# A change to a kernel

A Trainium2 kernel in Tile. Each change is traced through the code before it is run; then its result is given, and at the end why.

## The inputs

From the reference program:

~~~python
D_MODEL = 2048
BATCH = 1
SEQ = 256
DEPTH = 1
CHUNK = 64
D_MIX = D_MODEL
FOX_HEAD_DIM = 128
FOX_WIDTH = D_MIX // 2
FOX_HEADS = FOX_WIDTH // FOX_HEAD_DIM
Q_BLOCK = 128
MLSTM_HEAD_DIM = 256
MLSTM_WIDTH = D_MIX - FOX_WIDTH
MLSTM_HEADS = MLSTM_WIDTH // MLSTM_HEAD_DIM
CONV_K = 4
PEER_HEADS = 8
N_KEYS = 128
N_EXPERTS = N_KEYS * N_KEYS
PEER_TOPK = 16
PEER_QDIM = 256
PEER_TOKEN_BLOCK = 128
RMS_EPS = 1e-6
N_MOD = 6
kernel_name = "hybrid_fox_mlstm_peer_block"
_drawn_inputs = setup_inputs
def setup_inputs(seed: int = 0) -> dict:
    key = jax.random.key(seed)
    ks = jax.random.split(key, 24)
    n = jax.random.normal
    L = DEPTH
    in_cols = 3 * FOX_WIDTH + FOX_HEADS + 4 * MLSTM_WIDTH + 2 * MLSTM_HEADS
    return {
        "x": n(ks[0], (BATCH, SEQ, D_MODEL), jnp.float32),
        "c": n(ks[1], (BATCH, D_MODEL), jnp.float32),
        "w_ada": n(ks[2], (L, D_MODEL, N_MOD * D_MODEL), jnp.float32) * (0.5 * D_MODEL ** -0.5),
        "b_ada": n(ks[3], (L, N_MOD * D_MODEL), jnp.float32) * 0.02,
        "norm1_gain": 1.0 + 0.02 * n(ks[4], (L, D_MODEL), jnp.float32),
        "norm2_gain": 1.0 + 0.02 * n(ks[5], (L, D_MODEL), jnp.float32),
        "w_in": n(ks[6], (L, D_MODEL, in_cols), jnp.float32) * D_MODEL ** -0.5,
        "fox_f_bias": 3.0 + 0.1 * n(ks[7], (L, FOX_HEADS), jnp.float32),
        "fox_q_gain": 1.0 + 0.02 * n(ks[8], (L, FOX_HEAD_DIM), jnp.float32),
        "fox_k_gain": 1.0 + 0.02 * n(ks[9], (L, FOX_HEAD_DIM), jnp.float32),
        "mlstm_conv_w": n(ks[10], (L, CONV_K, 2 * MLSTM_WIDTH), jnp.float32) * CONV_K ** -0.5,
        "mlstm_conv_b": 0.02 * n(ks[11], (L, 2 * MLSTM_WIDTH), jnp.float32),
        "mlstm_i_bias": -1.0 + 0.1 * n(ks[12], (L, MLSTM_HEADS), jnp.float32),
        "mlstm_f_bias": 3.0 + 0.1 * n(ks[13], (L, MLSTM_HEADS), jnp.float32),
        "mlstm_head_gain": 1.0 + 0.02 * n(ks[14], (L, MLSTM_WIDTH), jnp.float32),
        "w_out": n(ks[15], (L, D_MIX, D_MODEL), jnp.float32) * D_MIX ** -0.5,
        "peer_w_query": n(ks[16], (L, D_MODEL, PEER_HEADS * PEER_QDIM), jnp.float32) * D_MODEL ** -0.5,
        "peer_sub_keys_1": n(ks[17], (L, N_KEYS, PEER_QDIM // 2), jnp.float32) * (PEER_QDIM // 2) ** -0.5,
        "peer_sub_keys_2": n(ks[18], (L, N_KEYS, PEER_QDIM // 2), jnp.float32) * (PEER_QDIM // 2) ** -0.5,
        "peer_expert_down": n(ks[19], (L, N_EXPERTS, D_MODEL), jnp.float32) * D_MODEL ** -0.5,
        "peer_expert_up": n(ks[20], (L, N_EXPERTS, D_MODEL), jnp.float32) * PEER_HEADS ** -0.5,
    }
def setup_inputs(seed=0):
    import zlib
    import numpy as np
    out = dict(_drawn_inputs(seed))
    spreads = {}
    factors = {'b_ada': 3.353,
     'norm1_gain': 8.0,
     'norm2_gain': 6.42,
     'fox_f_bias': 8.0,
     'fox_q_gain': 8.0,
     'fox_k_gain': 8.0,
     'mlstm_conv_b': 200.0,
     'mlstm_i_bias': 200.0,
     'mlstm_f_bias': 64.0,
     'mlstm_head_gain': 200.0,
     'mlstm_conv_w': 8.0}
    for name, (base, spread) in spreads.items():
        noise = np.random.default_rng([zlib.crc32(name.encode()), seed]).standard_normal(out[name].shape)
        drawn = base * np.exp(spread * noise) if base else spread * noise
        out[name] = __import__('jax').numpy.asarray(drawn.astype(out[name].dtype))
    for name, factor in factors.items():
        out[name] = (out[name] * factor).astype(out[name].dtype)
    return out
~~~

## The kernel

This version passes the check below. Parts that the changes do not touch are left out, as marked.

~~~python
from contextlib import ExitStack
import concourse.bass as bass
import concourse.tile as tile
from concourse import mybir
from concourse._compat import with_exitstack
F32 = mybir.dt.float32
F32R = mybir.dt.float32r
BF16 = mybir.dt.bfloat16
I32 = mybir.dt.int32
U32 = mybir.dt.uint32
AF = mybir.ActivationFunctionType
ALU = mybir.AluOpType
AX = mybir.AxisListType
PSUM = bass.MemoryType.PSUM
DRAM = bass.MemoryType.DRAM
P = 128
D = 2048
KD = D // P
T = 256
NT = T // P
EPS = 1e-6
NEG = -3.0e38
# ... lines 23 to 25 left out
FOX_H = 8
ML_H = 4
PEER_H = 8
TOPK = 16
R_F, R_B, R_I = 0, 32, 64
NNORM = 2 * FOX_H
GROUPS = (2, 4, 4, 4, 2)
LOOK = 7
MSTEP = (4, 5, 7, 9)
FSTEP = (12, 13, 15, 16, 17, 18, 19, 20)
GATES_AT = (3, 5, 7)
RATES = (0.5, 1.5, 1.2, 1.5, 0.8)
SPARE = 6
KU = 12
FY = D - KU * P
P_WEIGHTS, P_MIXERS, P_NORM = 300, 300, 200
@with_exitstack
def hybrid_block(ctx: ExitStack, tc: tile.TileContext, x, c, wada, cst, shp, wst, wg, wmv, wfv,
                 wmo, wout, wq, down, up, upr, out):
    nc = tc.nc
    const = ctx.enter_context(tc.tile_pool(name="const", bufs=1))
    ring = ctx.enter_context(tc.tile_pool(name="ring", bufs=4))
    small = ctx.enter_context(tc.tile_pool(name="small", bufs=2))
    psum = ctx.enter_context(tc.tile_pool(name="psum", bufs=4, space=PSUM))
    dram = ctx.enter_context(tc.tile_pool(name="dram", bufs=1, space=DRAM))
    def bank(shape, tag="ps"):
        return psum.tile(shape, F32, tag=tag, name=tag)
    def load(src, shape):
        t = ring.tile(shape, F32, tag="raw", name="raw")
        nc.sync.dma_start(t, src)
        return t
    def split(src, hi, lo):
        nc.scalar.activation(hi, src, AF.Copy)
        nc.vector.tensor_tensor(lo, src, hi.bitcast(F32), op=ALU.subtract)
    def weights(src, shape, pri=P_WEIGHTS, raw=None, hi=None, lo=None):
        if raw is None:
            raw = load(src, shape)
        if hi is None:
            hi = ring.tile(shape, F32R, tag="hi", name="whi", bufs=2)
            lo = ring.tile(shape, F32R, tag="lo", name="wlo", bufs=2)
        with tc.high_priority(offset=pri):
            i = nc.scalar.activation(hi, raw, AF.Copy)
            if pin[0]:
                tc.keep_in_program_order(i)
                pin[0] = False
            nc.vector.tensor_tensor(lo, raw, hi.bitcast(F32), op=ALU.subtract)
        return hi, lo
    pending = []
    credit = [0.0]
    rate = [0.0]
    spare = [False]
    pin = [False]
    def some_ada():
        credit[0] += rate[0]
        while pending and credit[0] >= 1:
            credit[0] -= 1
            ada(*pending.pop(0))
    ones = const.tile([P, P], F32, name="ones")
    nc.vector.memset(ones, 1.0)
    mod = const.tile([P, 6 * KD], F32, name="mod")
    xt = const.tile([P, KD, T], F32, name="xt")
    hh = const.tile([P, KD, T], F32R, tag="hh", name="hh")
    hl = const.tile([P, KD, T], F32R, tag="hl", name="hl")
    pa = tc.tile_pool(name="pa", bufs=1)
    pool_a = pa.__enter__()
    cb = const.tile([P, D], F32, name="cb")
    sq = [ring.tile([P, 8, T], F32, tag=tag, name="sq", bufs=2) for tag in ("hi", "lo")]
# ... lines 93 to 96 left out
    cs = const.tile([P, C_END], F32, name="cs")
    nc.sync.dma_start(cs, cst)
    sh = const.tile([P, 2 * P], F32, name="sh")
    nc.sync.dma_start(sh, shp[:, 0:2 * P])
    ident = sh[:, 0:P]
    iota = sh[:, P:2 * P]
    identb = const.tile([P, P], BF16, name="identb")
    nc.vector.tensor_copy(identb, ident)
    maskb = const.tile([P, P], BF16, name="maskb")
    eps = const.tile([P, 1], F32, name="eps")
    nc.vector.memset(eps, EPS)
    one = const.tile([P, 1], F32, name="one")
    nc.vector.memset(one, 1.0)
    wide = const.tile([P, 2 * NNORM], F32, name="wide")
    nc.vector.memset(wide, 0.0)
    nc.vector.memset(wide[:, NNORM:NNORM + 1], 1.0)
    nid = const.tile([P, FOX_H], F32R, name="nid")
    nc.vector.tensor_scalar(nid, ident[:, 0:FOX_H], -1.0, None, op0=ALU.mult)
    identw = const.tile([P, P], F32R, name="identw")
    nc.vector.tensor_copy(identw, ident)
    identr = identw[:NNORM, 0:NNORM]
    sel = const.tile([P, ML_H], F32R, name="sel")
    nc.vector.tensor_tensor(sel, ident[:, R_I:R_I + ML_H], ident[:, R_B:R_B + ML_H], op=ALU.subtract)
    qgain = const.tile([P, 1], F32, name="qgain")
    nc.vector.tensor_scalar(qgain, cs[:, C_FQ:C_FQ + 1], float(P) ** -0.5, None, op0=ALU.mult)
    mask = pool_a.tile([P, P], F32, tag="w", name="mask", bufs=2)
    nc.sync.dma_start(mask, shp[:, 2 * P:3 * P])
    nc.vector.tensor_copy(maskb, mask)
    for i in range(4):
        bc = bank([P, 512])
        nc.tensor.matmul(bc, ones[0:1], crow[:, i * 512:(i + 1) * 512], start=True, stop=True)
        nc.scalar.activation(cb[:, i * 512:(i + 1) * 512], bc, AF.Silu)
    def early(m, k):
        t = pool_a.tile([P, D], F32, tag="x8", name="early", bufs=8)
        nc.sync.dma_start(t, wada[m, k])
        return t
    def ada(m, k, raw=None):
        last = m > SCALE1 and k == KD - 1
        if raw is None:
            raw = early(m, k) if spare[0] else load(wada[m, k], [P, D])
        col = m * KD + k
        nc.vector.scalar_tensor_tensor(raw, raw, 1.0, cb, op0=ALU.mult, op1=ALU.mult,
                                       accum_out=mod[:, col:col + 1])
        if last:
            cols = slice(m * KD, (m + 1) * KD)
            bias = cs[:, C_ADA + m * KD:C_ADA + (m + 1) * KD]
            nc.vector.tensor_tensor(mod[:, cols], mod[:, cols], bias, op=ALU.add)
            if m == SCALE2:
                nc.vector.scalar_tensor_tensor(mod[:, cols], mod[:, cols], 1.0, cs[:, C_N2:C_N2 + KD],
                                               op0=ALU.add, op1=ALU.mult)
    def x8(name, dt=F32):
        return pool_a.tile([P, 8, T], dt, tag="x8", name=name, bufs=8)
    def rinv(ms):
        rt = small.tile([P, NT], F32, tag="rt", name="rt")
        nc.scalar.activation(rt, ms, AF.Sqrt, bias=eps, scale=1.0 / D)
        nc.vector.reciprocal(rt, rt)
        row = bank([P, T], "at")
        for t in range(NT):
            nc.tensor.matmul(row[:, t * P:(t + 1) * P], rt[:, t:t + 1].to_broadcast([P, P]), ident,
                             start=True, stop=True)
        return row
# ... lines 158 to 171 left out
    def fetch(j):
        kind, a, b = plan[j]
        if kind == "a":
            issued[j] = (early(SHIFT1, a), early(SCALE1, a))
        else:
            issued[j] = load(wst[a, b], [P, 2, 1024])
    def run_ahead(i, look):
        cost = 0
        for j in range(i, len(plan)):
            cost += 2 if plan[j][0] == "a" else 1
            if cost > look:
                break
            if j >= issue[0]:
                fetch(j)
                issue[0] = j + 1
    def ahead_done(i):
        return all(kind == "w" for kind, *_ in plan[i:])
    def norm(sums):
        for n in (2, 1):
            nc.vector.tensor_tensor(sums[:, 0:n], sums[:, 0:n], sums[:, n:2 * n], op=ALU.add)
        ms = bank([P, T], "at")
        nc.tensor.matmul(ms, ones, sums[:, 0], start=True, stop=True)
        r = pool_a.tile([P, T], F32, tag="h", name="r", bufs=2)
        nc.scalar.activation(r, ms, AF.Sqrt, bias=eps, scale=1.0 / D)
        nc.vector.reciprocal(r, r)
        return r
# ... lines 198 to 208 left out
    def first_mod(k, tiles):
# ... lines 210 to 213 left out
        sc = small.tile([P, 2], F32, tag="sc", name="sc", bufs=4)
# ... lines 215 to 222 left out
    dst = [None] * 4
    part = [None]
    def columns(n, kp, raw):
        k0 = max(sum(GROUPS[:i]) for i in range(len(GROUPS)) if sum(GROUPS[:i]) <= 2 * kp)
        k1 = min(sum(GROUPS[:i + 1]) for i in range(len(GROUPS)) if sum(GROUPS[:i + 1]) > 2 * kp)
# ... lines 228 to 267 left out
    mq, mk, fq, fk = dst
    def gemm_p(src, rh, rl, w=None):
        wh, wl = w or weights(src, [P, KD, P])
        some_ada()
        o = bank([P, T])
        for k in range(KD):
            nc.tensor.matmul(o, wh[:, k], rh(k), start=(k == 0), stop=False)
            nc.tensor.matmul(o, wh[:, k], rl(k), start=False, stop=False)
            nc.tensor.matmul(o, wl[:, k], rh(k), start=False, stop=(k == KD - 1))
        return o
    def h_hi(k):
        return hh[:, k]
    def h_lo(k):
        return hl[:, k]
    def gemm_t(src, dst, ch):
        o = [bank([P, 512]) for _ in range(NT)]
        for kq in range(4):
# ... lines 285 to 297 left out
    gp = gemm_p(wg, h_hi, h_lo)
    pre = xt[:, 2]
    nc.scalar.activation(pre, gp, AF.Identity, bias=cs[:, C_GB:C_GB + 1])
    ls = xt[:, 3]
    nc.scalar.activation(ls, pre, AF.Abs)
    nc.scalar.activation(ls, ls, AF.Exp, scale=-1.0)
    nc.scalar.activation(ls, ls, AF.Ln, bias=one)
# ... lines 305 to 314 left out
    zs = [pool_a.tile([P, T], F32R, name=f"z{i}") for i in range(2)]
    split(z, *zs)
    def conv(b):
        x1 = (mq if b < 8 else mk)[:, b % 8]
        acc = pool_a.tile([P, T], F32, tag="h", name="cacc", bufs=2)
        w = [cs[:, C_CW + 4 * b + j:C_CW + 4 * b + j + 1] for j in range(4)]
        nc.scalar.activation(acc, x1, AF.Identity, bias=cs[:, C_CB + b:C_CB + b + 1], scale=w[3])
        for j in (2, 1, 0):
            d = 3 - j
            nc.vector.scalar_tensor_tensor(acc[:, d:], x1[:, :T - d], w[j], acc[:, d:], op0=ALU.mult,
                                           op1=ALU.add)
        nc.scalar.activation(x1, acc, AF.Silu)
    def normalisers(squares, count, size):
# ... lines 328 to 335 left out
        nc.scalar.activation(rn, ps, AF.Sqrt, bias=eps[:NNORM], scale=1.0 / size)
        nc.vector.reciprocal(rn, rn)
        rs = [pool_a.tile([NNORM, T], F32R, tag=f"r{i}", name=f"r{i}", bufs=2) for i in range(2)]
        split(rn, *rs)
        yield rs
    def squared(src):
        sq = pool_a.tile([P, T], F32, tag="fsq", name="fsq", bufs=2)
        nc.scalar.activation(sq, src, AF.Square)
        return sq
    def norm_row(rn, j):
        o = bank([P, T], "at")
        for i in range(2):
            nc.tensor.matmul(o, identr[:, j:j + 1].to_broadcast([NNORM, P]), rn[i], start=(i == 0), stop=(i == 1))
        return o
    def transposed(w):
        tp = bank([P, 3, P], "at")
        nc.tensor.transpose(tp[:, 0], w[:, 0, 0:P], ident)
        nc.tensor.transpose(tp[:, 1], w[:, 1, 0:P], ident)
        nc.tensor.transpose(tp[:, 2], w[:, 1, P:T], ident)
        wt = pool_a.tile([P, 3, P], F32, bufs=3, tag="wt", name="wt")
        nc.scalar.activation(wt, tp, AF.Copy)
        return wt
    def weighted(o, v, wt):
        nc.tensor.matmul(o, v[0], wt[:, 0:2], start=True, stop=False, skip_group_check=True)
        nc.tensor.matmul(o[:, P:T], v[1], wt[:, 2], start=False, stop=True, skip_group_check=True)
    def mlstm(h):
        w = pool_a.tile([P, NT, T], F32, bufs=2, tag="w", name="w")
        for t in range(NT):
# ... lines 364 to 370 left out
            mm = small.tile([P, 4], F32, tag="mm", name="mm", bufs=4)
# ... lines 372 to 394 left out
    def mlstm_norm():
        rn = next(mnorm)
        for h in range(ML_H):
            rb = norm_row(rn, h)
            for j in range(2):
                b = 2 * h + j
                nc.vector.scalar_tensor_tensor(mq[:, b], rb, cs[:, C_HG + b:C_HG + b + 1], mq[:, b],
                                               op0=ALU.mult, op1=ALU.mult)
    mv = pool_a.tile([P, NT, 1024], F32, tag="x8", name="mv", bufs=8)
    fv = pool_a.tile([P, NT, 1024], F32, tag="x8", name="fv", bufs=8)
    cath = [None, None]
    catl = [None, None]
    def fox(h):
        w = pool_a.tile([P, NT, T], F32, bufs=2, tag="w", name="w")
        for t in range(NT):
# ... lines 410 to 418 left out
            mm = small.tile([P, 4], F32, tag="mm", name="mm", bufs=4)
# ... lines 420 to 431 left out
    def fox_norm(h):
        if h == 0:
            rn_fox.append(next(fnorm))
        for d, j, gain in ((fq, h, qgain), (fk, FOX_H + h, cs[:, C_FK:C_FK + 1])):
            rb = norm_row(rn_fox[0], j)
            nc.vector.scalar_tensor_tensor(d[:, h], rb, gain, d[:, h], op0=ALU.mult, op1=ALU.mult)
    rn_fox = []
    def gemm_o():
        cath[1], catl[1] = x8("mh", F32R), x8("ml", F32R)
        gate = []
        for b in range(8):
# ... lines 443 to 445 left out
            if b in GATES_AT:
                for b in gate:
                    e = xt[:, 6 + b % 2]
                    nc.scalar.activation(e, xt[:, 8 + b], AF.Sigmoid)
                    nc.vector.tensor_tensor(mq[:, b], mq[:, b], e, op=ALU.mult)
                    split(mq[:, b], cath[1][:, b], catl[1][:, b])
                gate = []
            yield
    def steps():
        for ch in range(2):
            yield from gemm_t(wmv, mv, ch)
        for ch in range(2):
            yield from gemm_t(wfv, fv, ch)
        yield from gemm_o()
    def mlstm_head(h):
        mlstm(h)
        next(mnorm)
        next(mnorm)
    todo = {i: [] for i in range(24)}
    for h in range(ML_H):
        todo[h] += [(conv, b) for b in (2 * h, 2 * h + 1, 8 + 2 * h, 9 + 2 * h)] + [(next, fnorm)] * 4
        todo[MSTEP[h]].append((mlstm_head, h))
    todo[MSTEP[3] + 1].append((mlstm_norm,))
    for h in range(FOX_H):
        todo[FSTEP[h] - 5].append((fox_norm, h))
        todo[FSTEP[h]].append((fox, h))
    cath[0], catl[0] = x8("fh", F32R), x8("fl", F32R)
    for i, _ in enumerate(steps()):
        rate[0] = RATES[1 + i // 8]
        spare[0] = i < SPARE
        with tc.high_priority(offset=P_MIXERS):
            for f, *a in todo[i]:
                f(*a)
    rate[0] = RATES[4]
    for i in range(2):
        nc.sync.dma_start(xt[:, i * 8:(i + 1) * 8], x[:, i * 8:(i + 1) * 8])
    def add_squares(sums, src, first):
        sq = pool_a.tile([P, T], F32, tag="fsq", name="fsq", bufs=2)
        nc.scalar.activation(sums if first else sq, src, AF.Square)
        if not first:
            nc.vector.tensor_tensor(sums, sums, sq, op=ALU.add)
    sums = pool_a.tile([P, T], F32, tag="h", name="sums", bufs=2)
    for b in range(KD):
        o = gemm_p(wout[b], lambda k: cath[k // 8][:, k % 8], lambda k: catl[k // 8][:, k % 8])
        g = mod[:, GATE1 * KD + b:GATE1 * KD + b + 1]
        with tc.high_priority(offset=P_NORM):
            nc.vector.scalar_tensor_tensor(xt[:, b], o, g, xt[:, b], op0=ALU.mult, op1=ALU.add)
            add_squares(sums, xt[:, b], b == 0)
        if b == KD - 4:
            table = small.tile([P, 1], F32, tag="rt", name="table")
            nc.scalar.activation(table, sums[:, 0:1], AF.Sqrt)
            qw = [x8("qh", F32R), x8("ql", F32R)]
            qw = weights(wq[0], [P, KD, P], hi=qw[0].rearrange("p a (b c) -> p (a b) c", c=P),
                         lo=qw[1].rearrange("p a (b c) -> p (a b) c", c=P))
    while pending:
        ada(*pending.pop(0))
    qw = [qw, weights(wq[1], [P, KD, P])]
    xn = [x8("xn"), x8("xn")]
    with tc.high_priority(offset=P_NORM):
        ms = bank([P, NT], "at")
        for t in range(NT):
            nc.tensor.matmul(ms[:, t:t + 1], sums[:, t * P:(t + 1) * P], ones[:, 0:1], start=True, stop=True)
        r = rinv(ms)
        for k in range(KD):
            a = mod[:, SCALE2 * KD + k:SCALE2 * KD + k + 1]
            sh2 = mod[:, SHIFT2 * KD + k:SHIFT2 * KD + k + 1]
            nc.vector.scalar_tensor_tensor(xn[k // 8][:, k % 8], xt[:, k], a, r, op0=ALU.mult, op1=ALU.mult)
            nc.scalar.activation(hh[:, k], xn[k // 8][:, k % 8], AF.Identity, bias=sh2)
        pin[0] = True
        qw.append(weights(wq[2], [P, KD, P], 0))
        for k in range(KD):
            sh2 = mod[:, SHIFT2 * KD + k:SHIFT2 * KD + k + 1]
            nc.vector.scalar_tensor_tensor(hl[:, k], xn[k // 8][:, k % 8], sh2, hh[:, k].bitcast(F32),
                                           op0=ALU.add, op1=ALU.subtract)
    qo = [bank([P, T]) for _ in range(2)]
    for o, (wh, wl) in zip(qo, qw[:2]):
        for k in range(KD):
            nc.tensor.matmul(o, wh[:, k], hh[:, k], start=(k == 0), stop=False)
        for k in range(KD):
            nc.tensor.matmul(o, wl[:, k], hh[:, k], start=False, stop=False)
    for o, (wh, wl) in zip(qo, qw[:2]):
        for k in range(KD):
            nc.tensor.matmul(o, wh[:, k], hl[:, k], start=False, stop=(k == KD - 1))
    pa.__exit__(None, None, None)
    pb = ctx.enter_context(tc.tile_pool(name="pb", bufs=2))
    pk_cm = tc.tile_pool(name="pk", bufs=2)
    pk = pk_cm.__enter__()
    ht = [pb.tile([P, D], F32, name=f"ht{t}", bufs=1) for t in range(NT)]
    def by_tokens(t, j):
        tp = bank([P, 4, P], "at")
        ts = slice(t * P, (t + 1) * P)
        for i in range(4):
            nc.tensor.matmul(tp[:, i], hh[:, 4 * j + i, ts], identw, start=True, stop=False)
            nc.tensor.matmul(tp[:, i], hl[:, 4 * j + i, ts], identw, start=False, stop=True)
        nc.scalar.activation(ht[t][:, j * 512:(j + 1) * 512], tp.rearrange("p i t -> p (i t)"), AF.Copy)
    tasks = []
    HK = PEER_H * TOPK
    def run_task():
        if tasks:
            f, *a = tasks.pop(0)
            f(*a)
    def top16(src, vals, idx, n):
        nc.vector.max(out=vals[:, 0:8], in_=src)
        nc.vector.max_index(out=idx[:, 0:8], in_max=vals[:, 0:8], in_values=src)
        scr = pk.tile([P, n], F32, tag="tk", name="tk")
        nc.vector.match_replace(out=scr, in_to_replace=vals[:, 0:8], in_values=src, imm_value=NEG)
        nc.vector.max(out=vals[:, 8:16], in_=scr)
        nc.vector.max_index(out=idx[:, 8:16], in_max=vals[:, 8:16], in_values=scr)
    ki = [pk.tile([P, PEER_H, 2, TOPK], F32, bufs=1, name=f"ki{t}") for t in range(NT)]
    vs = [pk.tile([P, PEER_H, TOPK], F32, bufs=1, name=f"vs{t}") for t in range(NT)]
    pos = [pk.tile([P, PEER_H, TOPK], U32, bufs=1, name=f"pos{t}") for t in range(NT)]
    NC = TOPK + (TOPK - 1) * 8
    def keys(h, t, ss):
        v = pk.tile([P, 2, TOPK], F32, tag="kv", name="kv")
        iu = pk.tile([P, 2, TOPK], U32, tag="ku", name="ku")
        for half in range(2):
            top16(ss[:, half], v[:, half], iu[:, half], P)
        nc.scalar.activation(ki[t][:, h], iu, AF.Copy)
        cand = pk.tile([P, NC], F32, tag="cand", name="cand")
        nc.scalar.activation(cand[:, 0:TOPK], v[:, 1], AF.Identity, bias=v[:, 0, 0:1])
        nc.vector.tensor_tensor(cand[:, TOPK:].rearrange("p (a b) -> p a b", b=8),
                                v[:, 0, 1:, None].to_broadcast([P, TOPK - 1, 8]),
                                v[:, 1, None, 0:8].to_broadcast([P, TOPK - 1, 8]), op=ALU.add)
        top16(cand, vs[t][:, h], pos[t][:, h], NC)
    slots = pk.tile([P, TOPK, HK], BF16, bufs=1, name="slots")
    keys8 = pk.tile([P, P, 8], BF16, bufs=1, name="keys8")
    later = pk.tile([P, PEER_H, 2, P], F32, tag="q", name="later")
    sp = [None]
    def query(u):
        o = qo[u] if u < 2 else gemm_p(wq[u], h_hi, h_lo, qw[2] if u == 2 else None)
        qs = pk.tile([P, T], F32, tag="qs", name="qs")
        nc.scalar.activation(qs, o, AF.Copy)
        return qs
    def scores(u, qs):
        h, half = divmod(u, 2)
        if half == 0:
            sp[0] = bank([P, NT, 2, P], "at")
        key = cs[:, C_K1 + half * P:C_K1 + (half + 1) * P]
        for t in range(NT):
            nc.tensor.matmul(sp[0][:, t, half], qs[:, t * P:(t + 1) * P], key, start=True, stop=True)
        if half:
            ss = pk.tile([P, 2, P], F32, tag="ss", name="ss")
            nc.scalar.activation(ss, sp[0][:, 0], AF.Copy)
            nc.scalar.activation(later[:, h], sp[0][:, 1], AF.Copy)
            tasks.append((keys, h, 0, ss))
    est = [pk.tile([P, 2, P], F32, bufs=1, name=f"est{t}") for t in range(NT)]
    esb = [pk.tile([P, P], BF16, bufs=1, name=f"esb{t}") for t in range(NT)]
    ev = [pb.tile([P, 3, PEER_H, TOPK], F32, name=f"e{t}", bufs=1) for t in range(NT)]
    idx = [pb.tile([P, HK], U32, name=f"idx{t}", bufs=1) for t in range(NT)]
    dots = [pk.tile([P, HK], F32, bufs=1, name=f"dots{t}") for t in range(NT)]
    def flat(tile, h0, h1):
        return tile[:, h0:h1].rearrange("p h k -> p (h k)")
    def chosen(t, h0, h1):
        n = (h1 - h0) * TOPK
        pf = flat(pos[t], h0, h1)
        pu = pk.tile([P, HK], U32, tag="pu", name="pu", bufs=1)
        nc.vector.tensor_scalar(pu[:, :n], pf, 3, None, op0=ALU.logical_shift_right)
        p8 = pk.tile([P, HK], BF16, tag="p8", name="p8", bufs=1)
        nc.vector.tensor_copy(p8[:, :n], pf)
        a = pk.tile([P, HK], BF16, tag="a0", name="a0", bufs=1)
        nc.vector.tensor_copy(a[:, :n], pu[:, :n])
        nc.vector.tensor_scalar(a[:, :n], a[:, :n], -1.0, 0.0, op0=ALU.add, op1=ALU.max)
        b = pk.tile([P, HK], BF16, tag="a1", name="a1", bufs=1)
        nc.vector.scalar_tensor_tensor(b[:, :n], a[:, :n], 1.0, a[:, :n], op0=ALU.is_ge, op1=ALU.add)
        nc.vector.scalar_tensor_tensor(b[:, :n], b[:, :n], -8.0, p8[:, :n], op0=ALU.mult, op1=ALU.add)
        for i, ab in enumerate((a, b)):
            lk = pk.tile([P, 2, TOPK, HK], BF16, tag="q", name="lk")
            oh, kx = lk[:, 0, :, :n], lk[:, 1, :, :n]
            nc.scalar.activation(kx.rearrange("p j (h k) -> p j h k", k=TOPK),
                                 ki[t][:, h0:h1, i, :].rearrange("p h j -> p j h")[:, :, :, None].to_broadcast(
                                     [P, TOPK, h1 - h0, TOPK]), AF.Copy)
            nc.vector.tensor_tensor(oh, slots[:, :, :n], ab[:, None, :n].to_broadcast([P, TOPK, n]),
                                    op=ALU.is_equal)
            nc.vector.tensor_tensor(oh, oh, kx, op=ALU.mult)
            for m in (8, 4, 2):
                nc.vector.tensor_tensor(oh[:, 0:m], oh[:, 0:m], oh[:, m:2 * m], op=ALU.add)
            nc.vector.tensor_tensor(flat(ev[t][:, i], h0, h1), oh[:, 0], oh[:, 1], op=ALU.add)
        nc.vector.scalar_tensor_tensor(idx[t][:, h0 * TOPK:h1 * TOPK], flat(ev[t][:, 0], h0, h1), float(P),
                                       flat(ev[t][:, 1], h0, h1), op0=ALU.mult, op1=ALU.add)
        ready.extend((t, k) for k in range(h0 * TOPK, h1 * TOPK))
    ready = []
    rows = [0]
    def first_products(n):
        for t, k in ready[:n]:
            tag, bufs = (("raw", 4), ("hi", 2), ("raw", 4), ("lo", 2))[rows[0] % 4]
            rows[0] += 1
            u = ring.tile([P, D], F32, tag=tag, name="rows", bufs=bufs)
            nc.gpsimd.indirect_dma_start(u, None, down, bass.IndirectOffsetOnAxis(ap=idx[t][:, k:k + 1], axis=0))
            nc.vector.scalar_tensor_tensor(u, u, 1.0, ht[t], op0=ALU.mult, op1=ALU.mult,
                                           accum_out=dots[t][:, k:k + 1])
        del ready[:n]
    def softmax(t):
        g = ev[t][:, 2]
        nc.vector.tensor_tensor(g, vs[t], vs[t][:, :, 0:1].to_broadcast([P, PEER_H, TOPK]), op=ALU.subtract)
        nc.scalar.activation(g, g, AF.Exp)
        gs = pk.tile([P, PEER_H], F32, tag="gs", name="gs")
        nc.vector.reduce_sum(gs, g, axis=AX.X)
        nc.vector.reciprocal(gs, gs)
        nc.vector.tensor_tensor(g, g, gs[:, :, None].to_broadcast([P, PEER_H, TOPK]), op=ALU.mult)
    def turned(t):
        w = flat(ev[t][:, 2], 0, PEER_H)
        nc.scalar.activation(dots[t], dots[t], AF.Gelu)
        nc.vector.tensor_tensor(w, w, dots[t], op=ALU.mult)
        ep = bank([P, 3, P], "at")
        for i in range(3):
            nc.tensor.transpose(ep[:, i], flat(ev[t][:, i], 0, PEER_H), ident)
        nc.scalar.activation(est[t][:, 0], ep[:, 0], AF.Copy)
        nc.scalar.activation(est[t][:, 1], ep[:, 2], AF.Copy)
        nc.scalar.activation(esb[t], ep[:, 1], AF.Copy)
    TB = 16
    gd = dram.tile([16, P, T, 8], F32, name="gd")
    kept = []
    GK = 4
    def gates(tb):
        if tb == 0:
            kept.extend(const.tile([P, 2, T, 8], F32, tag=tag, name="kept") for tag in ("hh", "hl"))
        stage = pk.tile([P, 16, TB, 8], F32, tag="q", name="stage")
        ts = slice(tb * TB, (tb + 1) * TB)
        for t4 in range(TB // 4):
            if t4 % 2 == 0:
                half, t8 = divmod(tb * TB + t4 * 4, P)
                o1 = pk.tile([P, 8, P], F32, tag="o1", name="o1")
                nc.vector.tensor_tensor(o1, iota[:, None, :].to_broadcast([P, 8, P]),
                                        est[half][:, 0, t8:t8 + 8, None].to_broadcast([P, 8, P]),
                                        op=ALU.is_equal)
                o2 = pk.tile([P, P, 8], BF16, tag="ss", name="o2")
                nc.vector.tensor_tensor(o2, keys8, esb[half][:, None, t8:t8 + 8].to_broadcast([P, P, 8]),
                                        op=ALU.is_equal)
            gp = bank([P, 4, P], "at")
            for i in range(4):
                tl = (t4 % 2) * 4 + i
                o2g = pk.tile([P, P], F32, tag="o2g", name="o2g", bufs=8)
                if half and i % 2:
                    nc.vector.tensor_scalar(o2g, o2[:, :, tl], est[half][:, 1, t8 + tl:t8 + tl + 1], None,
                                            op0=ALU.mult)
                else:
                    nc.scalar.activation(o2g, o2[:, :, tl], AF.Copy, scale=est[half][:, 1, t8 + tl:t8 + tl + 1])
                nc.tensor.matmul(gp[:, i], o1[:, tl], o2g, start=True, stop=True)
            dst = stage[:, :, t4 * 4:(t4 + 1) * 4, :].rearrange("p g t e -> p t g e")
            src = gp.rearrange("p t (g e) -> p t g e", e=8)
            if half and t4 in (0, 2):
                nc.vector.tensor_copy(dst, src)
            else:
                nc.scalar.activation(dst, src, AF.Copy)
        nc.sync.dma_start(gd[GK:, :, ts, :].rearrange("g p t e -> p g t e"), stage[:, GK:])
        for i in range(2):
            nc.sync.dma_start(kept[i][:, :, ts, :], stage[:, 2 * i:2 * i + 2])
    qs = query(0)
    for u in range(1, 2 * PEER_H):
        behind, qs = qs, query(u)
        scores(u - 1, behind)
        if u == 2:
            nc.scalar.activation(slots, iota[:, 0:TOPK, None].to_broadcast([P, TOPK, HK]), AF.Copy)
            nc.scalar.activation(keys8, iota[:, :, None].to_broadcast([P, P, 8]), AF.Copy)
        if u < 9:
            by_tokens((u - 1) // 4, (u - 1) % 4)
        run_task()
        first_products(1)
        if u in (4, 8):
            chosen(0, u // 2 - 2, u // 2)
    scores(2 * PEER_H - 1, qs)
    while tasks:
        first_products(3)
        run_task()
    chosen(0, 4, 8)
    tasks += [(keys, h, 1, later[:, h]) for h in range(PEER_H)]
    tasks.insert(4, (chosen, 1, 0, 4))
    tasks += [(chosen, 1, 4, 8)]
    waiting = sum(t == 0 for t, _ in ready)
    each = waiting // (len(tasks) + 2)
    while tasks:
        first_products(each)
        run_task()
    while ready and ready[0][0] == 0:
        first_products(1)
    softmax(0)
    turned(0)
    HB = P // TB
    for tb in range(HB):
        first_products(14)
        gates(tb)
    softmax(1)
    first_products(len(ready))
    turned(1)
    for tb in range(HB, 2 * HB):
        gates(tb)
    pk_cm.__exit__(None, None, None)
    pc = ctx.enter_context(tc.tile_pool(name="pc", bufs=2))
    acc = [pc.tile([P, FY], F32, name=f"acc{t}", bufs=1) for t in range(NT)]
    o = [bank([P, 2, T], "ps" if i < 4 else "at") for i in range(KU // 2)]
    gt = {}
    def gated(b):
        if b == 0:
            gt.update((i, kept[i // 2][:, i % 2]) for i in range(GK))
        if b // 2 >= GK and b % 2 == 0:
            gt[b // 2] = pc.tile([P, T, 8], F32, tag="g", name="g")
            nc.sync.dma_start(gt[b // 2], gd[b // 2])
        j = (b % 2) * 4
        w = pc.tile([P, 2, 4, T], F32R, tag="w", name="w2")
        split(gt[b // 2][:, :, j:j + 4].rearrange("p t j -> p j t"), w[:, 0], w[:, 1])
        return w
    def second_rows(t, k):
        u = pc.tile([P, FY], F32, tag="u", name="rows2", bufs=8)
        nc.gpsimd.indirect_dma_start(u, None, upr, bass.IndirectOffsetOnAxis(ap=idx[t][:, k:k + 1], axis=0))
        w = flat(ev[t][:, 2], 0, PEER_H)[:, k:k + 1]
        if k == 0:
            nc.vector.tensor_scalar(acc[t], u, w, None, op0=ALU.mult)
        else:
            nc.vector.scalar_tensor_tensor(acc[t], u, w, acc[t], op0=ALU.mult, op1=ALU.add)
    def add_rows(t):
        ts = slice(t * P, (t + 1) * P)
        for k0 in range(0, KD - KU, 4):
            tp = bank([P, 4, P], "at")
            for i in range(4):
                nc.tensor.transpose(tp[:, i], acc[t][:, (k0 + i) * P:(k0 + i + 1) * P], ident)
            for i in range(4):
                k = KU + k0 + i
                nc.vector.scalar_tensor_tensor(xt[:, k, ts], tp[:, i], mod[:, GATE2 * KD + k:GATE2 * KD + k + 1],
                                               xt[:, k, ts], op0=ALU.mult, op1=ALU.add)
    ended = []
    left = [(t, k) for t in range(NT) for k in range(HK)]
    for b in range(P // 4):
        w = gated(b)
        if b < KD:
            ada(GATE2, b)
        for q in range(KU // 4):
            vh, vl = weights(up[b, q], [P, 4, 512])
            for i in range(4):
                ob = o[2 * q + i // 2][:, i % 2]
                cols = slice(i * P, (i + 1) * P)
                for j in range(4):
                    flags = dict(start=(b == 0 and j == 0 and i % 2 == 0), skip_group_check=True)
                    nc.tensor.matmul(ob, vh[:, j, cols], w[:, 0, j], stop=False, **flags)
                    flags["start"] = False
                    nc.tensor.matmul(ob, vh[:, j, cols], w[:, 1, j], stop=False, **flags)
                    nc.tensor.matmul(ob, vl[:, j, cols], w[:, 0, j],
                                     stop=(b == P // 4 - 1 and j == 3 and i % 2 == 1), **flags)
            for _ in range(3):
                if left:
                    t, k = left.pop(0)
                    second_rows(t, k)
                    if k == HK - 1 and b < KD:
                        ended.append(t)
                    elif k == HK - 1:
                        add_rows(t)
            if b == KD and ended:
                add_rows(ended.pop())
    for k in range(KD):
        if k < KU:
            nc.vector.scalar_tensor_tensor(xt[:, k], o[k // 2][:, k % 2], mod[:, GATE2 * KD + k:GATE2 * KD + k + 1],
                                           xt[:, k], op0=ALU.mult, op1=ALU.add)
        if k % 2:
            nc.sync.dma_start(out[:, k - 1:k + 1], xt[:, k - 1:k + 1])
def layouts(inputs):
# ... lines 800 to 802 left out
    def percol(v):
        return v.reshape(-1, P).T
    def blocks(w):
        return f(w.reshape(KD, P, -1, P).transpose(2, 1, 0, 3))
    def chunks(w):
        return f(w.reshape(4, 4, P, -1, 512).transpose(3, 0, 2, 1, 4))
    w_in = a["w_in"][0]
    o = {}
# ... lines 811 to 843 left out
    o["wout"] = blocks(a["w_out"][0])
    o["wq"] = blocks(a["peer_w_query"][0])
    o["down"] = f(a["peer_expert_down"][0])
    up = a["peer_expert_up"][0]
    o["up"] = f(up[:, :KU * P].reshape(P, 32, 4, KU // 4, 512).transpose(1, 3, 0, 2, 4))
    o["upr"] = f(up[:, KU * P:])
    return o
def kernel(**inputs):
# ... lines 852 to 858 left out
    for name, a in layouts(inputs).items():
        arrays[f"in_{name}"] = a
        args[name] = nc.dram_tensor(f"in_{name}", a.shape, _mybir.dt.from_np(a.dtype), kind="ExternalInput").ap()
    args["out"] = nc.dram_tensor("out_0", (P, KD, T), F32, kind="ExternalOutput").ap()
# ... lines 863 to 868 left out
~~~

## The check

Each version is built for the chip and then run in the instruction-level simulator with its race detector on. The run must end, and the outputs must be finite and agree with the reference within bounds. A version can fail by a data race, a semaphore race, a deadlock, NaN or inf, wrong values, a read of memory that it has not written, or a refusal by the build. The simulator fills memory that was never written with NaN and refuses most reads of bytes that still belong to an earlier tile. Tile gives a tile its slot at its first write; tiles of one tag take their slots in the order in which the code first writes them, while other ready work may be reordered; a deadlock over slots is found when the kernel is built.

## Change 1, to the kernel above

~~~diff
--- before.py
+++ after.py
@@ -36,6 +36,7 @@
 GATES_AT = (3, 5, 7)
 RATES = (0.5, 1.5, 1.2, 1.5, 0.8)
 SPARE = 6
+EARLY = 40
 KU = 12
 FY = D - KU * P
 P_WEIGHTS, P_MIXERS, P_NORM = 300, 300, 200
@@ -50,14 +51,17 @@
     dram = ctx.enter_context(tc.tile_pool(name="dram", bufs=1, space=DRAM))
     def bank(shape, tag="ps"):
         return psum.tile(shape, F32, tag=tag, name=tag)
+    loads = [0]
+    both = [True]
     def load(src, shape):
-        t = ring.tile(shape, F32, tag="raw", name="raw")
+        loads[0] += both[0]
+        t = ring.tile(shape, F32, tag=("raw", "rawb")[loads[0] % 2 if both[0] else 0], name="raw", bufs=2)
         nc.sync.dma_start(t, src)
         return t
     def split(src, hi, lo):
         nc.scalar.activation(hi, src, AF.Copy)
         nc.vector.tensor_tensor(lo, src, hi.bitcast(F32), op=ALU.subtract)
-    def weights(src, shape, pri=P_WEIGHTS, raw=None, hi=None, lo=None):
+    def weights(src, shape, pri=P_WEIGHTS, raw=None, hi=None, lo=None, rest=nc.vector):
         if raw is None:
             raw = load(src, shape)
         if hi is None:
@@ -68,7 +72,7 @@
             if pin[0]:
                 tc.keep_in_program_order(i)
                 pin[0] = False
-            nc.vector.tensor_tensor(lo, raw, hi.bitcast(F32), op=ALU.subtract)
+            rest.tensor_tensor(lo, raw, hi.bitcast(F32), op=ALU.subtract)
         return hi, lo
     pending = []
     credit = [0.0]
@@ -499,6 +503,7 @@
                          lo=qw[1].rearrange("p a (b c) -> p (a b) c", c=P))
     while pending:
         ada(*pending.pop(0))
+    both[0] = False
     qw = [qw, weights(wq[1], [P, KD, P])]
     xn = [x8("xn"), x8("xn")]
     with tc.high_priority(offset=P_NORM):
@@ -530,7 +535,8 @@
     pb = ctx.enter_context(tc.tile_pool(name="pb", bufs=2))
     pk_cm = tc.tile_pool(name="pk", bufs=2)
     pk = pk_cm.__enter__()
-    ht = [pb.tile([P, D], F32, name=f"ht{t}", bufs=1) for t in range(NT)]
+    ht = [pk.tile([P, D], F32, name=f"ht{t}", bufs=1) for t in range(NT)]
+    acc = [pb.tile([P, FY], F32, name=f"acc{t}", bufs=1) for t in range(NT)]
     def by_tokens(t, j):
         tp = bank([P, 4, P], "at")
         ts = slice(t * P, (t + 1) * P)
@@ -568,11 +574,12 @@
                                 v[:, 1, None, 0:8].to_broadcast([P, TOPK - 1, 8]), op=ALU.add)
         top16(cand, vs[t][:, h], pos[t][:, h], NC)
     slots = pk.tile([P, TOPK, HK], BF16, bufs=1, name="slots")
-    keys8 = pk.tile([P, P, 8], BF16, bufs=1, name="keys8")
+    nc.scalar.activation(slots, iota[:, 0:TOPK, None].to_broadcast([P, TOPK, HK]), AF.Copy)
     later = pk.tile([P, PEER_H, 2, P], F32, tag="q", name="later")
     sp = [None]
     def query(u):
-        o = qo[u] if u < 2 else gemm_p(wq[u], h_hi, h_lo, qw[2] if u == 2 else None)
+        o = qo[u] if u < 2 else gemm_p(wq[u], h_hi, h_lo, qw[2] if u == 2 else weights(
+            wq[u], [P, KD, P], rest=nc.gpsimd))
         qs = pk.tile([P, T], F32, tag="qs", name="qs")
         nc.scalar.activation(qs, o, AF.Copy)
         return qs
@@ -588,8 +595,7 @@
             nc.scalar.activation(ss, sp[0][:, 0], AF.Copy)
             nc.scalar.activation(later[:, h], sp[0][:, 1], AF.Copy)
             tasks.append((keys, h, 0, ss))
-    est = [pk.tile([P, 2, P], F32, bufs=1, name=f"est{t}") for t in range(NT)]
-    esb = [pk.tile([P, P], BF16, bufs=1, name=f"esb{t}") for t in range(NT)]
+    est = [pk.tile([P, 3, P], F32, bufs=1, name=f"est{t}") for t in range(NT)]
     ev = [pb.tile([P, 3, PEER_H, TOPK], F32, name=f"e{t}", bufs=1) for t in range(NT)]
     idx = [pb.tile([P, HK], U32, name=f"idx{t}", bufs=1) for t in range(NT)]
     dots = [pk.tile([P, HK], F32, bufs=1, name=f"dots{t}") for t in range(NT)]
@@ -627,9 +633,10 @@
     rows = [0]
     def first_products(n):
         for t, k in ready[:n]:
-            tag, bufs = (("raw", 4), ("hi", 2), ("raw", 4), ("lo", 2))[rows[0] % 4]
+            tags = ("rawb", "gr") if rows[0] < EARLY else ("rawb", "gr", "raw", "hi")
+            tag = tags[rows[0] % len(tags)]
             rows[0] += 1
-            u = ring.tile([P, D], F32, tag=tag, name="rows", bufs=bufs)
+            u = ring.tile([P, D], F32, tag=tag, name="rows", bufs=2)
             nc.gpsimd.indirect_dma_start(u, None, down, bass.IndirectOffsetOnAxis(ap=idx[t][:, k:k + 1], axis=0))
             nc.vector.scalar_tensor_tensor(u, u, 1.0, ht[t], op0=ALU.mult, op1=ALU.mult,
                                            accum_out=dots[t][:, k:k + 1])
@@ -649,9 +656,8 @@
         ep = bank([P, 3, P], "at")
         for i in range(3):
             nc.tensor.transpose(ep[:, i], flat(ev[t][:, i], 0, PEER_H), ident)
-        nc.scalar.activation(est[t][:, 0], ep[:, 0], AF.Copy)
-        nc.scalar.activation(est[t][:, 1], ep[:, 2], AF.Copy)
-        nc.scalar.activation(esb[t], ep[:, 1], AF.Copy)
+        nc.scalar.activation(est[t][:, 0:2], ep[:, 0:2], AF.Copy)
+        nc.scalar.activation(est[t][:, 2], ep[:, 2], AF.Copy)
     TB = 16
     gd = dram.tile([16, P, T, 8], F32, name="gd")
     kept = []
@@ -661,53 +667,79 @@
             kept.extend(const.tile([P, 2, T, 8], F32, tag=tag, name="kept") for tag in ("hh", "hl"))
         stage = pk.tile([P, 16, TB, 8], F32, tag="q", name="stage")
         ts = slice(tb * TB, (tb + 1) * TB)
-        for t4 in range(TB // 4):
-            if t4 % 2 == 0:
-                half, t8 = divmod(tb * TB + t4 * 4, P)
-                o1 = pk.tile([P, 8, P], F32, tag="o1", name="o1")
-                nc.vector.tensor_tensor(o1, iota[:, None, :].to_broadcast([P, 8, P]),
-                                        est[half][:, 0, t8:t8 + 8, None].to_broadcast([P, 8, P]),
-                                        op=ALU.is_equal)
-                o2 = pk.tile([P, P, 8], BF16, tag="ss", name="o2")
-                nc.vector.tensor_tensor(o2, keys8, esb[half][:, None, t8:t8 + 8].to_broadcast([P, P, 8]),
-                                        op=ALU.is_equal)
-            gp = bank([P, 4, P], "at")
-            for i in range(4):
-                tl = (t4 % 2) * 4 + i
-                o2g = pk.tile([P, P], F32, tag="o2g", name="o2g", bufs=8)
-                if half and i % 2:
-                    nc.vector.tensor_scalar(o2g, o2[:, :, tl], est[half][:, 1, t8 + tl:t8 + tl + 1], None,
-                                            op0=ALU.mult)
+        half, t0 = divmod(tb * TB, P)
+        col = est[half]
+        for t8 in range(0, TB, 8):
+            oh = ring.tile([P, 2, 8, P], F32, tag="lo", name="oh", bufs=2)
+            tok = slice(t0 + t8, t0 + t8 + 8)
+            if half == 0:
+                for i in range(2):
+                    for tl in range(8):
+                        t = t0 + t8 + tl
+                        nc.scalar.activation(oh[:, i, tl], iota, AF.Abs, bias=col[:, i, t:t + 1], scale=-1.0)
+                nc.scalar.activation(oh, oh, AF.Relu, scale=-1.0, bias=one)
+                for tl in range(8):
+                    t = t0 + t8 + tl
+                    nc.scalar.activation(oh[:, 1, tl], oh[:, 1, tl], AF.Copy, scale=col[:, 2, t:t + 1])
+            else:
+                if t8 == 0:
+                    nc.vector.tensor_tensor(oh[:, 0], iota[:, None, :].to_broadcast([P, 8, P]),
+                                            col[:, 0, tok, None].to_broadcast([P, 8, P]), op=ALU.is_equal)
                 else:
-                    nc.scalar.activation(o2g, o2[:, :, tl], AF.Copy, scale=est[half][:, 1, t8 + tl:t8 + tl + 1])
-                nc.tensor.matmul(gp[:, i], o1[:, tl], o2g, start=True, stop=True)
-            dst = stage[:, :, t4 * 4:(t4 + 1) * 4, :].rearrange("p g t e -> p t g e")
-            src = gp.rearrange("p t (g e) -> p t g e", e=8)
-            if half and t4 in (0, 2):
-                nc.vector.tensor_copy(dst, src)
-            else:
-                nc.scalar.activation(dst, src, AF.Copy)
+                    for tl in range(8):
+                        t = t0 + t8 + tl
+                        nc.scalar.activation(oh[:, 0, tl], iota, AF.Abs, bias=col[:, 0, t:t + 1], scale=-1.0)
+                    nc.scalar.activation(oh[:, 0], oh[:, 0], AF.Relu, scale=-1.0, bias=one)
+                for tl in range(8):
+                    t = t0 + t8 + tl
+                    nc.vector.tensor_scalar(oh[:, 1, tl], iota, col[:, 1, t:t + 1], col[:, 2, t:t + 1],
+                                            op0=ALU.is_equal, op1=ALU.mult)
+            for t4 in range(0, 8, 4):
+                gp = bank([P, 4, P], "at")
+                for i in range(4):
+                    nc.tensor.matmul(gp[:, i], oh[:, 0, t4 + i], oh[:, 1, t4 + i], start=True, stop=True)
+                nc.scalar.activation(stage[:, :, t8 + t4:t8 + t4 + 4, :].rearrange("p g t e -> p t g e"),
+                                     gp.rearrange("p t (g e) -> p t g e", e=8), AF.Copy)
         nc.sync.dma_start(gd[GK:, :, ts, :].rearrange("g p t e -> p g t e"), stage[:, GK:])
         for i in range(2):
             nc.sync.dma_start(kept[i][:, :, ts, :], stage[:, 2 * i:2 * i + 2])
+    left = [(t, k) for t in range(NT) for k in range(0, HK, 4)]
+    ended = []
+    def second_rows():
+        t, k0 = left.pop(0)
+        u = ring.tile([P, 4, FY], F32, tag="gr", name="rows2", bufs=2)
+        for i in range(4):
+            k = k0 + i
+            nc.gpsimd.indirect_dma_start(u[:, i], None, upr, bass.IndirectOffsetOnAxis(ap=idx[t][:, k:k + 1], axis=0))
+        for i in range(4):
+            w = flat(ev[t][:, 2], 0, PEER_H)[:, k0 + i:k0 + i + 1]
+            if k0 + i == 0:
+                nc.vector.tensor_scalar(acc[t], u[:, i], w, None, op0=ALU.mult)
+            else:
+                nc.vector.scalar_tensor_tensor(acc[t], u[:, i], w, acc[t], op0=ALU.mult, op1=ALU.add)
+        if k0 == HK - 4:
+            ended.append(t)
     qs = query(0)
     for u in range(1, 2 * PEER_H):
         behind, qs = qs, query(u)
         scores(u - 1, behind)
-        if u == 2:
-            nc.scalar.activation(slots, iota[:, 0:TOPK, None].to_broadcast([P, TOPK, HK]), AF.Copy)
-            nc.scalar.activation(keys8, iota[:, :, None].to_broadcast([P, P, 8]), AF.Copy)
-        if u < 9:
-            by_tokens((u - 1) // 4, (u - 1) % 4)
+        if u == 1:
+            for j in range(4):
+                by_tokens(0, j)
+        if 5 <= u < 9:
+            by_tokens(1, u - 5)
         run_task()
-        first_products(1)
-        if u in (4, 8):
+        first_products(2)
+        if u in (2, 4):
+            chosen(0, u // 2 - 1, u // 2)
+        elif u % 4 == 0:
             chosen(0, u // 2 - 2, u // 2)
     scores(2 * PEER_H - 1, qs)
+    both[0] = True
     while tasks:
-        first_products(3)
+        first_products(2)
         run_task()
-    chosen(0, 4, 8)
+    chosen(0, 6, 8)
     tasks += [(keys, h, 1, later[:, h]) for h in range(PEER_H)]
     tasks.insert(4, (chosen, 1, 0, 4))
     tasks += [(chosen, 1, 4, 8)]
@@ -721,17 +753,17 @@
     softmax(0)
     turned(0)
     HB = P // TB
+    softmax(1)
     for tb in range(HB):
         first_products(14)
         gates(tb)
-    softmax(1)
     first_products(len(ready))
     turned(1)
     for tb in range(HB, 2 * HB):
         gates(tb)
+        second_rows()
     pk_cm.__exit__(None, None, None)
     pc = ctx.enter_context(tc.tile_pool(name="pc", bufs=2))
-    acc = [pc.tile([P, FY], F32, name=f"acc{t}", bufs=1) for t in range(NT)]
     o = [bank([P, 2, T], "ps" if i < 4 else "at") for i in range(KU // 2)]
     gt = {}
     def gated(b):
@@ -744,14 +776,6 @@
         w = pc.tile([P, 2, 4, T], F32R, tag="w", name="w2")
         split(gt[b // 2][:, :, j:j + 4].rearrange("p t j -> p j t"), w[:, 0], w[:, 1])
         return w
-    def second_rows(t, k):
-        u = pc.tile([P, FY], F32, tag="u", name="rows2", bufs=8)
-        nc.gpsimd.indirect_dma_start(u, None, upr, bass.IndirectOffsetOnAxis(ap=idx[t][:, k:k + 1], axis=0))
-        w = flat(ev[t][:, 2], 0, PEER_H)[:, k:k + 1]
-        if k == 0:
-            nc.vector.tensor_scalar(acc[t], u, w, None, op0=ALU.mult)
-        else:
-            nc.vector.scalar_tensor_tensor(acc[t], u, w, acc[t], op0=ALU.mult, op1=ALU.add)
     def add_rows(t):
         ts = slice(t * P, (t + 1) * P)
         for k0 in range(0, KD - KU, 4):
@@ -762,14 +786,22 @@
                 k = KU + k0 + i
                 nc.vector.scalar_tensor_tensor(xt[:, k, ts], tp[:, i], mod[:, GATE2 * KD + k:GATE2 * KD + k + 1],
                                                xt[:, k, ts], op0=ALU.mult, op1=ALU.add)
-    ended = []
-    left = [(t, k) for t in range(NT) for k in range(HK)]
+    step = [0.0]
+    rate = (len(left) + 0.5) / (P // 4 * KU // 4 - 6)
+    third = [0]
+    def up_weights(b, q):
+        third[0] += 1
+        if third[0] % 3:
+            return weights(up[b, q], [P, 4, 512])
+        hi = pc.tile([P, 4, 512], F32R, name="hi3", bufs=1)
+        lo = pc.tile([P, 4, 512], F32R, name="lo3", bufs=1)
+        return weights(up[b, q], [P, 4, 512], hi=hi, lo=lo)
     for b in range(P // 4):
         w = gated(b)
         if b < KD:
             ada(GATE2, b)
         for q in range(KU // 4):
-            vh, vl = weights(up[b, q], [P, 4, 512])
+            vh, vl = up_weights(b, q)
             for i in range(4):
                 ob = o[2 * q + i // 2][:, i % 2]
                 cols = slice(i * P, (i + 1) * P)
@@ -780,16 +812,12 @@
                     nc.tensor.matmul(ob, vh[:, j, cols], w[:, 1, j], stop=False, **flags)
                     nc.tensor.matmul(ob, vl[:, j, cols], w[:, 0, j],
                                      stop=(b == P // 4 - 1 and j == 3 and i % 2 == 1), **flags)
-            for _ in range(3):
-                if left:
-                    t, k = left.pop(0)
-                    second_rows(t, k)
-                    if k == HK - 1 and b < KD:
-                        ended.append(t)
-                    elif k == HK - 1:
-                        add_rows(t)
-            if b == KD and ended:
-                add_rows(ended.pop())
+            step[0] += rate
+            while left and step[0] >= 1:
+                step[0] -= 1
+                second_rows()
+        if ended:
+            add_rows(ended.pop())
     for k in range(KD):
         if k < KU:
             nc.vector.scalar_tensor_tensor(xt[:, k], o[k // 2][:, k % 2], mod[:, GATE2 * KD + k:GATE2 * KD + k + 1],
~~~

### Trace

1. Hunks in order.
- `EARLY = 40`: constant for `first_products`.
- `load`: tag `raw` (4 slots) becomes `raw`/`rawb`, 2 slots each, alternating while `both[0]`.
- `weights`: parameter `rest` picks the engine of the `lo` subtract.
- `both[0] = False` before `wq[1]`.
- `ht` moves to `pk`; `acc` ([P, 512] F32, twice) moves to `pb`.
- `keys8` removed; `slots` written at allocation.
- `query`: u ≥ 3 subtracts on `nc.gpsimd`.
- `est` becomes [P, 3, P]; `esb` removed.
- `first_products`: tags `rawb`, `gr` (new in `ring`), later also `raw`, `hi`.
- `turned`: two copies from `ep`.
- `gates`: `oh` [P, 2, 8, P] in `ring` tag `lo`; `o1`, `o2`, `o2g` removed.
- `second_rows`: four rows into tag `gr`; `left` has 64 entries.
- Query loop: new schedule for `by_tokens` and `chosen`; `softmax(1)` earlier; `second_rows()` after `gates(8..15)`.
- Last loop: `hi3`/`lo3` in `pc`, rate-driven `second_rows`, `add_rows` per b.

2. Tags `raw`/`rawb`. Does a third tile of one tag wait on a reader that waits on it? In `weights` a raw tile is read by the `hi` copy and the `lo` subtract, which need `hi`/`lo` slots held by earlier tiles of those tags. With `both` false, `wq[1]` and `wq[2]` take the two `raw` slots. `wq[0]` uses `x8` tiles, so `hi`/`lo` hold `wq[1]` and `wq[2]`, and both raws are released after their splits. The look-ahead `run_ahead` with `LOOK = 7` is driven from lines left out. With strict alternation over two tags of 2 slots each, the total of four slots is kept.

3. SBUF space in `ring`. Before: raw 4×8 + hi 16 + lo 16 = 64 KiB. After: raw 16, rawb 16, hi 16, lo 16, gr 2×8192 B = 16, total 80 KiB. `ring` is entered on `ctx` and is open through the whole kernel, including while `pa` is open. The question is whether `const`, `ring` and `pa` still fit together.

4. Sum for the `pa` phase, per partition.
- `const`: xt, hh, hl 16384 each = 49152; cb 8192; ones 512; mod 384; sh 1024; identb 256; maskb 256; wide 128; identw 512; nid 32; eps, one, sel, qgain about 32 each = 128. Subtotal 60576, without `cs`.
- `cs`: `C_END` is left out. The printed uses need two key blocks of 128 columns, 96 ada bias, 16 N2, 64 + 16 conv, 8 head gain and a few more: at least 460 columns, 1840 B. `const` ≥ 62416.
- `ring` after: 81920.
- `pa`: x8 8×8192 = 65536; w 2×2048 = 4096; h 2×1024 = 2048; z0, z1 2048; r0, r1 2×2×1024 = 4096; fsq 2048; wt 3×1536 = 4608. Subtotal 84480.
- `small`: a few hundred bytes.

The total before the change is 62416 + 65536 + 84480 = 212432 B plus `small`. The Trainium skill, SBUF — State Buffer, gives about 208 KiB usable on trn2, 212992 B, out of 224 KiB active, 229376 B. The passing version therefore sits within about 600 B of the usable figure, which agrees with a kernel packed to the limit. After the change the total is 228816 B plus `small` and unseen tiles: 15.5 KiB over the usable size, and within 560 B of the physical size.

5. What could close this? Tag `gr` is first written after `pa.__exit__`, and a tile takes its slot at first write. If the address range of `gr` were reserved only from that point, the `pa` phase would not grow. A tag's slots belong to its pool, and this pool spans `pa`. The code closes `pa` and `pk` by hand precisely to free ranges, and it reuses `hh`/`hl` tags in `const` and `hi`/`lo` in `ring` instead of adding tags to outer pools. No printed line shrinks `const` or `pa` by 16 KiB. On the printed lines the budget is exceeded.

6. `pk` phase, if `gr` counted only here. `const` 62.4 KB + `ring` 81920 + `pb` (acc 4096, ev 3072, idx 1024 = 8192) + `pk`. `pk` holds ht 16384, q 16384, slots 4096, ki 2048, vs and pos 2048, tk 1088, cand 1088, kv and ku 512, qs 2048, ss 2048, est 3072, dots 1024, pu/p8/a0/a1 1280, gs 64, total 53184. The sum is about 205.7 KB, under 212992. In the `pc` phase: g 16384, w 16384, hi3 and lo3 16384 = 49152, smaller still. The overflow belongs to the `pa` phase only.

7. Coverage of `chosen`. `tasks` receives `keys(h)` at u = 2h+2 and `run_task` runs it in the same trip. u=2: `chosen(0,0,1)`; u=4: `(1,2)`; u=8: `(2,4)`, with heads 2 and 3 run at u=6 and 8; u=12: `(4,6)`; after the loop `(6,8)`, once head 7 has run. All `pos` and `ki` entries are written before they are read. `ht[0]` is complete at u=1 and the first product comes at u=3.

8. Row slots. `ready` gets 16 entries at u=2, consumed two per trip over u=3..15: 26 rows, all below `EARLY`, so they use `rawb` and `gr` while weights use `raw`. Each row is freed by its own vector instruction. `raw` and `hi` join at row 40, after the last `query`. No cycle arises.

9. GpSimd subtract. Operands are SBUF tiles, so the PSUM ban is respected. The output `lo` is F32R written by GpSimd; the Trainium skill does not say whether that is accepted. This is a possible second refusal at build.

10. One-hot values. `Abs(-iota + idx)` then `Relu(1 - x)` gives 1 at equality and 0 at integer distance ≥ 1. Indices up to 127 are exact. `est[:, 0:2]` holds both indices and `est[:, 2]` the weight, matching `col[:, 2]`. All 16 rows of `oh` are written in each branch before the matmuls. `oh` is 8192 B, the size of a `lo` slot.

11. `add_rows` timing. After eight early calls `left` has 56 entries; `P // 4 * KU // 4 - 6` = 90; rate = 56.5/90 = 0.628. Half 0 needs 24 more calls: step 39 gives 24.48, which is b=12, q=2. `add_rows(0)` is then traced at the end of b=12 and reads `mod[:, GATE2*KD + 12..15]`. `ada(GATE2, 12)` has run, but columns 13 to 15 are written only at b=13..15, and the bias is added at k=15. The removed guard `b == KD and ended` prevented this. `mod` is never cleared, so these reads hit unwritten bytes on every schedule. Half 1 ends at step 90 (56.5), b=29, which is safe.

12. Weighing. Two faults stand. The SBUF total of step 4 is met at build, before anything runs; it depends on `ring` holding `gr` while `pa` is open. The unwritten `mod` columns of step 11 are certain at run time if the build succeeds, and would appear as an unwritten read or NaN. A pass is not expected either way. The forecast is a refusal by the build for lack of space, with the unwritten read next in line.

Verdict before the run: the build refuses it (chance of passing: 2 in 100).

### Result

The version was refused by the build.

~~~text
ValueError: Not enough space for pool "pa" with 82.5 kb per partition, max_allocated=0 in MemoryType.SB. There was 66.5 kb per partition left
  Pool allocated at kernel.py:94
  line 892, in kernel: hybrid_block(tc, **args)
~~~

## Trying a fix

Steps 3 to 5 found it: `pa` asks for 82.5 kb, 66.5 kb is left, and the missing 16 kb is `gr` in `ring`. `pb`, opened after `pa` closes, can hold both users' tiles. Step 11's early `add_rows` is mended too: it must wait until `b` is 15.

~~~diff
--- before.py
+++ after.py
@@ -637,5 +637,5 @@
             tag = tags[rows[0] % len(tags)]
             rows[0] += 1
-            u = ring.tile([P, D], F32, tag=tag, name="rows", bufs=2)
+            u = (pb if tag == "gr" else ring).tile([P, D], F32, tag=tag, name="rows", bufs=2)
             nc.gpsimd.indirect_dma_start(u, None, down, bass.IndirectOffsetOnAxis(ap=idx[t][:, k:k + 1], axis=0))
             nc.vector.scalar_tensor_tensor(u, u, 1.0, ht[t], op0=ALU.mult, op1=ALU.mult,
@@ -708,5 +708,5 @@
     def second_rows():
         t, k0 = left.pop(0)
-        u = ring.tile([P, 4, FY], F32, tag="gr", name="rows2", bufs=2)
+        u = pb.tile([P, 4, FY], F32, tag="gr", name="rows2", bufs=2)
         for i in range(4):
             k = k0 + i
@@ -817,5 +817,5 @@
                 step[0] -= 1
                 second_rows()
-        if ended:
+        if ended and b >= KD - 1:
             add_rows(ended.pop())
     for k in range(KD):
~~~

Without `gr`, `ring` returns to 64 KiB and leaves 82.5 kb, exactly what `pa` asks for. Later `pb` takes 24576 B and `pk` 53184 B, or `pc` 49152 B, within those 84480 B. At `b` 15 the gate columns and their bias are written before `add_rows(0)`; half 1 follows at 29. Remaining risks are the F32R write by GpSimd and the split of `raw` in the left-out look-ahead. A pass is likely. Chance of passing: 77 in 100.

The patched version passed the check.

The run confirms that the kernel with `gr` in `pb` builds and passes the check; it was not run on a chip. The patch cures the fault and keeps the shared `gr` slots. It gives up the early `add_rows(0)`, held from `b` 12 to 15. By the same sums a pool of its own for `gr`, opened after `pa.__exit__`, should serve as well, but no run shows it. No run tested the `b >= KD - 1` hunk alone, so that hunk is not proven.

## Why change 1 failed

The deciding rule is borne out by the message and the passing run: the tags of an open pool count against a pool opened inside it, even a tag first written after that inner pool closes. Before the change `ring` had no tag beyond `raw`, `hi` and `lo`, and that size left `pa` exactly its room, with no margin by these figures.

On a chip. The build refuses this version, so no program exists and nothing reaches a chip.

The trace in hindsight. The forecast of a refusal for lack of space was right, and steps 3 to 5 decided it. Step 4 rested on left-out lines for `cs`. The result settles step 5's doubt: `gr` counts while `pa` is open.

Step 4: "15.5 KiB over the usable size" falls short; the message gives 82.5 − 66.5 = 16.

Step 11: "columns 13 to 15" unwritten holds in the code for `add_rows(0)` at b=12. That failure was never run, and the patched version removes it with `b >= KD - 1`.

Step 9's doubt closes for the check only: the patched version keeps `rest=nc.gpsimd`. Step 6's fit holds too, since that version carries `gr` in `pb` beside `pk`.

To carry over. When a change adds a tag to a pool, add `bufs` times the size of the tag's largest tile to every phase in which that pool is open, including phases that end before the tag is first written, and sum the tightest one in bytes.
